# A change to a kernel

A Trainium2 kernel in raw Bass. Each change is traced through the code before it is run; then its result is given, and at the end why.

## The inputs

From the reference program:

~~~python
D_MODEL = 1024
BATCH = 1
SEQ = 512
DEPTH = 2
CHUNK = 128
SGU_GROUPS = 8
SGU_WIDTH = D_MODEL
SGU_GROUP_DIM = SGU_WIDTH // SGU_GROUPS
SB_HEADS = 8
SB_HEAD_DIM = 128
SB_WIDTH = SB_HEADS * SB_HEAD_DIM
Q_BLOCK = 128
D_FF = 4 * D_MODEL
CONV_WIDTH = 3
N_MOD = 6
EPS = 1e-6
IN_COLS = 2 * SGU_WIDTH + 3 * SB_WIDTH + 2 * D_MODEL
kernel_name = "hybrid_sgu_stickbreaking_convffn_trunk"
_drawn_inputs = setup_inputs
def setup_inputs(seed: int = 0) -> dict:
    key = jax.random.key(seed)
    ks = jax.random.split(key, 20)
    L, D = DEPTH, D_MODEL
    nrm = lambda k, shape, sc: jax.random.normal(k, shape, jnp.float32) * sc
    return {
        "x": nrm(ks[0], (BATCH, SEQ, D), 1.0),
        "c": nrm(ks[1], (BATCH, D), 1.0),
        "w_ada": nrm(ks[2], (L, D, N_MOD * D), 0.1 * D ** -0.5),
        "b_ada": nrm(ks[3], (L, N_MOD * D), 0.05),
        "g_pre_mix": 1.0 + nrm(ks[4], (L, D), 0.05),
        "g_post_mix": 1.0 + nrm(ks[5], (L, D), 0.05),
        "g_pre_ffn": 1.0 + nrm(ks[6], (L, D), 0.05),
        "g_post_ffn": 1.0 + nrm(ks[7], (L, D), 0.05),
        "w_in": nrm(ks[8], (L, D, IN_COLS), D ** -0.5),
        "g_sgu": 1.0 + nrm(ks[9], (L, SGU_WIDTH), 0.05),
        "w_spatial": nrm(ks[10], (L, SGU_GROUPS, CHUNK, CHUNK), CHUNK ** -0.5),
        "b_spatial": 1.0 + nrm(ks[11], (L, SGU_GROUPS, CHUNK), 0.1),
        "w_a_out": nrm(ks[12], (L, SGU_WIDTH, D), SGU_WIDTH ** -0.5),
        "w_b_out": nrm(ks[13], (L, SB_WIDTH, D), SB_WIDTH ** -0.5),
        "w_o": nrm(ks[14], (L, D, D), D ** -0.5),
        "w_up": nrm(ks[15], (L, D, 2 * D_FF), D ** -0.5),
        "conv_w": nrm(ks[16], (L, CONV_WIDTH, 2 * D_FF), CONV_WIDTH ** -0.5),
        "conv_b": nrm(ks[17], (L, 2 * D_FF), 0.02),
        "w_down": nrm(ks[18], (L, D_FF, D), D_FF ** -0.5),
    }
def setup_inputs(seed=0):
    import zlib
    import numpy as np
    out = dict(_drawn_inputs(seed))
    spreads = {}
    factors = {}
    for name, (base, spread) in spreads.items():
        noise = np.random.default_rng([zlib.crc32(name.encode()), seed]).standard_normal(out[name].shape)
        drawn = base * np.exp(spread * noise) if base else spread * noise
        out[name] = __import__('jax').numpy.asarray(drawn.astype(out[name].dtype))
    for name, factor in factors.items():
        out[name] = (out[name] * factor).astype(out[name].dtype)
    return out
~~~

## The kernel

This version passes the check below. Parts that the changes do not touch are left out, as marked.

~~~python
from contextlib import ExitStack
import concourse.bass as bass
from concourse import mybir
F32 = mybir.dt.float32
F32R = mybir.dt.float32r
BF16 = mybir.dt.bfloat16
ALU = mybir.AluOpType
ACT = mybir.ActivationFunctionType
P = 128
D = 1024
S = 512
DEPTH = 2
KT = D // P
NC = S // P
HEADS = 8
DFF = 4 * D
QUARTERS = 4
# ... lines 18 to 23 stand in the diff
U_GA = U_HEAD + 4 * HEADS
U_GB = U_GA + KT
U_O = U_GB + 2 * KT
U_FFN = U_O + KT
UPQ = PAIRS // QUARTERS
FQ = 2 * UPQ + KT
# ... lines 30 to 36 stand in the diff
C_GPREF = 64
C_GPOSTF = 72
C_GSGU = 80
C_CB = 88
C_CW = C_CB + 2 * PAIRS
COLS = C_CW + 3 * 2 * PAIRS
SHIFT_M, SCALE_M, GATE_M, SHIFT_F, SCALE_F, GATE_F = (8 * i for i in range(6))
MODS = 48
# ... lines 45 to 50 stand in the diff
    with ExitStack() as ctx:
        def sb(name, shape, dt=F32):
            return ctx.enter_context(nc.sbuf_tensor(name, shape, dt))
        def sem(name):
            return ctx.enter_context(nc.semaphore(name))
        X = sb("X", [P, KT, S])
        HH, HL = sb("HH", [P, KT, S], F32R), sb("HL", [P, KT, S], F32R)
        AH, AL = sb("AH", [P, KT, S], F32R), sb("AL", [P, KT, S], F32R)
        OH, OL = sb("OH", [P, KT, S], F32R), sb("OL", [P, KT, S], F32R)
        M = sb("M", [P, KT, S])
        raw = sb("raw", [P, RAW, D])
        WH, WL = sb("WH", [P, RING, KT, P], F32R), sb("WL", [P, RING, KT, P], F32R)
        SC = sb("SC", [P, 14 * S], F32R)
        T = sb("T", [P, 5, S])
        ada = sb("ada", [P, D])
# ... lines 66 to 73 stand in the diff
        tmp_tri = sb("tmp_tri", [P, P])
        ntri, nones = sb("ntri", [P, P], F32R), sb("nones", [P, P], F32R)
        strict, negm = sb("strict", [P, P], BF16), sb("negm", [P, P], BF16)
        stats = sb("stats", [P, NC, 2, 6])
# ... lines 78 to 82 left out
        ATH = {j: SPH[0] if j == 0 else SC[:, 2560 + off[j] - S:2560 + off[j] - S + n_keys(j)] for j in range(NC)}
        ATL = {j: SPL[0] if j == 0 else SC[:, 3328 + off[j] - S:3328 + off[j] - S + n_keys(j)] for j in range(NC)}
        QH, QL, KH, KL, VH, VL = (SC[:, 4096 + S * i:4096 + S * (i + 1)] for i in range(6))
# ... lines 86 to 104 stand in the diff
        ln_var, ln_root, vn_ready = sem("ln_var"), sem("ln_root"), sem("vn_ready")
        u_gelu, f_done, a_ready = sem("u_gelu"), sem("f_done"), sem("a_ready")
        q_evac, k_evac, vb_evac, ao_evac = sem("q_evac"), sem("k_evac"), sem("vb_evac"), sem("ao_evac")
# ... lines 108 to 112 left out
        gb_sig, merged = sem("gb_sig"), sem("merged")
        wo_sq, wo_evac, wo_acc = sem("wo_sq"), sem("wo_evac"), sem("wo_acc")
        tap2, conved, gelued, g_ready = sem("tap2"), sem("conved"), sem("gelued"), sem("g_ready")
        dn_added, dn_sq, dn_acc = sem("dn_added"), sem("dn_sq"), sem("dn_acc")
        out_landed = sem("out_landed")
        act_stage, dve_stage, pe_stage = sem("act_stage"), sem("dve_stage"), sem("pe_stage")
        block = ctx.enter_context(nc.Block())
        def next_layer(l, size, k):
            return nc.s_assert_within(l * size + k + size, size, DEPTH * size - 1,
                                      skip_runtime_bounds_check_because="only where l + 1 is a layer")
        def col(l, c):
# ... lines 124 to 134 stand in the diff
            with sp.Fori(0, (DEPTH * UNITS - RAW) // RAW) as i:
                for s in range(RAW):
# ... lines 137 to 143 stand in the diff
        def _(pool):
            nc.gpsimd.memset(ones[:, :], 1.0).then_inc(pool_consts, 1)
# ... lines 146 to 150 left out
            with pool.Fori(0, DEPTH * UNITS // RING) as i:
                for s in range(RING):
                    pool.wait_ge(w_hi, i * RING + (s + 1))
                    nc.gpsimd.tensor_tensor(WL[:, s].rearrange("p k n -> p (k n)"), raw[:, s % RAW],
                                            WH[:, s].rearrange("p k n -> p (k n)").bitcast(F32),
# ... lines 156 to 195 stand in the diff
            act.wait_ge(c_landed, 16)
# ... lines 197 to 228 stand in the diff
                        act.wait_ge(arg_masked, l * 32 + h * 4 + (NC - j))
                        if j < 2:
                            act.wait_ge(attn_ready, l * 32 + h * 4 + (NC - j - 2))
                        nc.scalar.activation(T[:, 3 + j % 2, 0:n_keys(j)], ps[4 + j][:, 0:n_keys(j)],
# ... lines 233 to 256 stand in the diff
                        e = T[:, 3 + j % 2, 0:n]
                        act.wait_ge(z_done, l * 32 + h * 4 + (NC - j))
# ... lines 259 to 265 left out
                        act.drain()
                        nc.scalar.activation(e, e, ACT.Ln, bias=1.0).then_inc(ln1p, 1)
# ... lines 268 to 279 stand in the diff
                    if u == 1:
                        exps(HEADS - 1, (1, 0))
                    if u >= 2:
                        for v in (0, 1, 2) if u == 2 else (u,):
                            if v >= 4:
                                act.wait_ge(ga_used, l * KT + v - 4 + 1 + 4)
                            if v == 3:
# ... lines 287 to 316 stand in the diff
                    nc.scalar.activation(T[:, s], ps[s][:, :], ACT.Identity, scale=col(l, tile + (C_CW + 4 * PAIRS)),
                                         bias=col(l, tile + C_CB)).then_inc(tap2, 1)
                def quarter(q, last):
# ... lines 320 to 328 stand in the diff
                                    act.wait_ge(ada_used, l * ADA_USES + k + (ADA_IN + 2))
                                    act.dma_start(ada[:, :], w_ada[bass.ds(next_layer(l, MODS, k), 1)].rearrange(
                                        "o p n -> (o p) n")).then_inc(ada_landed, 16)
                            if s % 2:
# ... lines 333 to 357 stand in the diff
                dve.wait_ge(unit_done, l * UNITS + i * 4 + (base + s + 1 + RING))
            def hi_lo(hi, lo, src, done):
# ... lines 360 to 362 left out
            def ada_unit(l, j):
                dve.wait_ge(ada_landed, l * MODS * 16 + (j + 1) * 16)
                nc.vector.tensor_tensor_reduce(out=ada[:, :], in0=ada[:, :], in1=cact[:, :], scale=1.0, scalar=0.0,
                                               op0=ALU.mult, op1=ALU.add, accum_out=acc[:, 0:1]).then_inc(ada_used, 1)
                dve.drain()
# ... lines 368 to 411 stand in the diff
            nc.vector.tensor_scalar(nones[:, :], ones[:, :], -1.0, None, ALU.mult)
            nc.vector.tensor_scalar(strict[:, :], tmp_tri[:, :], -1.0, 1.0, ALU.mult, ALU.add)
            nc.vector.tensor_scalar(negm[:, :], tmp_tri[:, :], -1e30, None, ALU.mult).then_inc(dve_consts, 1)
# ... lines 415 to 431 stand in the diff
            dve.sem_inc(q_split, 1)
            dve.sem_inc(k_split, 1)
            dve.sem_inc(o_split, 1)
# ... lines 435 to 437 left out
            dve.sem_inc(wo_acc, 2)
            dve.sem_inc(conved, 4)
            dve.sem_inc(g_ready, 2)
# ... lines 441 to 449 stand in the diff
                ws = T[:, 3:5].rearrange("p a b -> p (a b)").rearrange("p (g t) -> p g t", g=KT)
                nc.vector.tensor_tensor(ws, ws, tmp_tri[:, :].unsqueeze(1).to_broadcast([P, KT, P]), ALU.mult)
                dve.drain()
                hi_lo(WSH, WSL, T[:, 3:5].rearrange("p a b -> p (a b)"), ws_split)
                dve.drain()
                with dve.Fori(0, KT // 4) as i:
# ... lines 456 to 467 stand in the diff
                ins.then_inc(ln_var, 1)
                dve.wait_ge(ln_root, l + 1)
# ... lines 470 to 552 left out
                with dve.Fori(0, KT // 2) as i:
                    for s in (1, 3):
# ... lines 555 to 562 left out
                        hi_lo(AH[:, bass.ds(g, 1)].rearrange("p o t -> p (o t)"),
# ... lines 564 to 581 stand in the diff
                        for s in range(4):
                            tile = q * UPQ + i * 2 + (s // 2 + PAIRS * (s % 2))
# ... lines 584 to 599 left out
                            if s == 3:
                                with dve.If(l < DEPTH - 1):
                                    k = q * (UPQ // 2) + i
                                    dve.wait_ge(ada_landed, (l * MODS + k + (ADA_IN + 1)) * 16)
                                    nc.vector.tensor_tensor_reduce(
                                        out=ada[:, :], in0=ada[:, :], in1=cact[:, :], scale=1.0, scalar=0.0,
                                        op0=ALU.mult, op1=ALU.add, accum_out=acc[:, 0:1]).then_inc(ada_used, 1)
                                    dve.drain()
# ... lines 608 to 677 stand in the diff
                        pe.wait_ge(a_ready, l * KT + g - 1 + 4)
                    for c in range(NC):
                        last = mm3(ps[4 + g % 2][:, c * P:(c + 1) * P], AH[:, g, c * P:(c + 1) * P],
                                   AL[:, g, c * P:(c + 1) * P], WSH[:, g * P:(g + 1) * P],
# ... lines 682 to 689 stand in the diff
                    if u == 3:
                        pe.wait_ge(vn_ready, l * NC + NC)
# ... lines 692 to 767 left out
                pe.sem_inc(pe_stage, 1)
                with pe.Fori(0, KT // 2) as i:
# ... lines 770 to 795 stand in the diff
    from concourse.bass_utils import run_bass_kernel_spmd as run
# ... lines 797 to 804 left out
    a_out, b_out, w_o, up = flat(a["w_a_out"]), flat(a["w_b_out"]), flat(a["w_o"]), flat(a["w_up"])
    pair = lambda *w: np.stack(w, axis=2).reshape(L, -1, P, KT * P)
    up = pair(up[:, :PAIRS], up[:, PAIRS:])
# ... lines 808 to 833 left out
~~~

## The check

Each version is built for the chip and then run in the instruction-level simulator with its race detector on. The run must end, and the outputs must be finite and agree with the reference within bounds. A version can fail by a data race, a semaphore race, a deadlock, NaN or inf, wrong values, a read of memory that it has not written, or a refusal by the build. The simulator fills memory that was never written with NaN and refuses most reads of bytes that still belong to an earlier tile.

## Change 1, to the kernel above

~~~diff
--- before.py
+++ after.py
@@ -18,6 +18,7 @@
 PAIRS = DFF // P
 SCALE = float(P) ** -0.5
 EPS = 1e-6
+HALF = S // 2
 U_V = 0
 U_U = U_V + KT
 U_HEAD = U_U + KT
@@ -30,7 +31,11 @@
 UNITS = U_FFN + QUARTERS * FQ
 RING = 4
 RAW = 2
-AHEAD = 2
+DN_ITEMS = (QUARTERS - 1) * KT + 12
+def wo_item(k):
+    if k < 4:
+        return k, slice(0, S)
+    return 4 + k % 4, half(0 if k < 8 else 1)
 C_BADA = 0
 C_GPREM = 48
 C_GPOSTM = 56
@@ -45,6 +50,8 @@
 ADA_FIRST = 16
 ADA_IN = MODS - ADA_FIRST
 ADA_USES = ADA_IN + 1 + ADA_FIRST
+def half(hf):
+    return slice(hf * HALF, (hf + 1) * HALF)
 def n_keys(j):
     return S - P * j
 def build(nc, xT, cvec, w_stream, w_ada, cols_d, w_sp, b_sp, outT):
@@ -66,8 +73,8 @@
         cact = sb("cact", [P, D])
         cols = sb("cols", [P, DEPTH * COLS])
         mod = sb("mod", [P, DEPTH * MODS])
-        acc = sb("acc", [P, 4])
-        coef = sb("coef", [P, 2, KT])
+        acc = sb("acc", [P, ADA_FIRST])
+        coef = sb("coef", [P, 3, KT])
         eps = sb("eps", [P, 1])
         ident = sb("ident", [P, P])
         ones = sb("ones", [P, P])
@@ -86,19 +93,20 @@
         WSH, WSL = SC[:, 0:D], SC[:, D:2 * D]
         M_tok = M[:, :, :].rearrange("p m t -> p (m t)").rearrange("p (c d) -> p c d", c=NC)
         ADA0 = [T[:, 0:2].rearrange("p a b -> p (a b)"), T[:, 3:5].rearrange("p a b -> p (a b)"), ada[:, :]]
+        Y_BANKS, X_BANKS = (6, 5), (7, 6)
         GA_BANKS = (0, 1, 2, 4)
         GB_BANKS = (5, 6, 7, 3)
         ps = [ctx.enter_context(nc.psum_tensor(f"ps{i}", [P, S], F32)) for i in range(8)]
         w_landed = [sem(f"w_landed{i}") for i in range(RAW)]
         w_hi, w_split, unit_done = sem("w_hi"), sem("w_split"), sem("unit_done")
+        half_done = sem("half_done")
         x_landed, cols_landed, c_landed = sem("x_landed"), sem("cols_landed"), sem("c_landed")
-        ada_landed, ada_used, ada_bias = sem("ada_landed"), sem("ada_used"), sem("ada_bias")
+        ada_landed, ada_used, ada_first = sem("ada_landed"), sem("ada_used"), sem("ada_first")
         ada0_landed = [sem(f"ada0_landed{i}") for i in range(3)]
         c_ready = sem("c_ready")
         bsp_landed, ws_landed = sem("bsp_landed"), sem("ws_landed")
         pool_consts, dve_consts = sem("pool_consts"), sem("dve_consts")
         ws_split = sem("ws_split")
-        coef_ready = sem("coef_ready")
         xsq, xsum, xroot, xnorm, h_hi, h_ready = (sem(n) for n in ("xsq", "xsum", "xroot", "xnorm", "h_hi", "h_ready"))
         y_sumsq, y_sum, y_root, x_new = (sem(n) for n in ("y_sumsq", "y_sum", "y_root", "x_new"))
         v_gelu, v_tr, v_copied = sem("v_gelu"), sem("v_tr"), sem("v_copied")
@@ -124,11 +132,12 @@
             return cols[:, bass.ds(l * COLS + c, 1)]
         @block.sync
         def _(sp):
-            sp.dma_start(X[:, :, :], xT).then_inc(x_landed, 16)
             for k in range(ADA_FIRST):
                 if k >= 3:
-                    sp.wait_ge(ada_bias, k - 2)
+                    sp.wait_ge(ada_first, k - 2)
                 sp.dma_start(ADA0[k % 3], w_ada[k]).then_inc(ada0_landed[k % 3], 16)
+                if k == 2:
+                    sp.dma_start(X[:, :, :], xT).then_inc(x_landed, 16)
                 if k == 8:
                     for n in range(RAW):
                         sp.dma_start(raw[:, n], w_stream[n]).then_inc(w_landed[n], 16)
@@ -137,7 +146,7 @@
                     sp.wait_ge(w_split, i * RAW + (s + 1))
                     sp.dma_start(raw[:, s], w_stream[bass.ds(i * RAW + (s + RAW), 1)].rearrange("o p n -> (o p) n")
                                  ).then_inc(w_landed[s], 16)
-            sp.wait_ge(x_new, (DEPTH * 2 + 1) * KT)
+            sp.wait_ge(x_new, (DEPTH * 2 + 1) * 2 * KT)
             sp.dma_start(outT, X[:, :, :]).then_inc(out_landed, 16)
             sp.wait_ge(out_landed, 16)
         @block.gpsimd
@@ -156,40 +165,42 @@
                                             ALU.subtract).then_inc(w_split, 1)
         @block.scalar
         def _(act):
-            def split(l, n, s):
-                act.wait_ge(w_landed[s % RAW], (l * (UNITS // 2) + n // 2 + 1) * 16 if isinstance(n, int)
-                            else (l * (UNITS // 2) + n[0] * 2 + (n[1] // 2 + 1)) * 16)
-                act.wait_ge(unit_done, l * UNITS + n + 1 if isinstance(n, int)
-                            else l * UNITS + n[0] * 4 + (n[1] + 1))
-                nc.scalar.activation(WH[:, s].rearrange("p k n -> p (k n)"), raw[:, s % RAW],
+            def split(l, i, n):
+                act.wait_ge(w_landed[n % RAW], (l * (UNITS // RAW) + i * (RING // RAW) + (n // RAW + 1)) * 16)
+                act.wait_ge(unit_done, l * UNITS + i * RING + (n + 1))
+                nc.scalar.activation(WH[:, n % RING].rearrange("p k n -> p (k n)"), raw[:, n % RAW],
                                      ACT.Copy).then_inc(w_hi, 1)
             def ahead(l, i, base, s):
-                split(l, (i, base + s + AHEAD), (s + AHEAD) % RING)
+                split(l, i, base + s + RING)
             def ready(l, i, base, s):
                 act.wait_ge(unit_done, l * UNITS + i * 4 + (base + s + 1 + RING))
             def load_ada(l, j):
                 act.wait_ge(ada_used, l * ADA_USES + j + 2)
                 act.dma_start(ada[:, :], w_ada[bass.ds(l * MODS + (j + ADA_FIRST), 1)].rearrange("o p n -> (o p) n")
                               ).then_inc(ada_landed, 16)
-            def squares(l, which):
-                n = 2 * l + which
+            def square(n, hf, ms):
+                for m in ms:
+                    act.wait_ge(x_new, (n * 2 + hf) * KT + (m + 1))
+                    nc.scalar.activation(M[:, m, half(hf)], X[:, m, half(hf)], ACT.Square).then_inc(xsq, 1)
+            def root(bank, hf, summed, rooted, count):
+                act.wait_ge(summed, count)
+                b = ps[bank][:, half(hf)]
+                nc.scalar.activation(b, b, ACT.Sqrt, bias=eps[:, 0:1], scale=1.0 / D).then_inc(rooted, 1)
+            def x_root(n, hf):
+                root(X_BANKS[hf], hf, xsum, xroot, n * 2 + (hf + 1))
+            def y_root_of(n, hf):
+                root(Y_BANKS[hf], hf, y_sum, y_root, n * 2 + (hf + 1))
+            def shifted(n, hf):
                 for m in range(KT):
-                    act.wait_ge(x_new, n * KT + m + 1)
-                    nc.scalar.activation(M[:, m], X[:, m], ACT.Square).then_inc(xsq, 1)
-                act.wait_ge(xsum, n + 1)
-                nc.scalar.activation(ps[7][:, :], ps[7][:, :], ACT.Sqrt, bias=eps[:, 0:1], scale=1.0 / D
-                                     ).then_inc(xroot, 1)
-            def shifted(l, which):
-                n = 2 * l + which
-                shift = SHIFT_F if which else SHIFT_M
-                for m in range(KT):
-                    act.wait_ge(xnorm, n * KT + m + 1)
-                    nc.scalar.activation(HH[:, m], M[:, m], ACT.Identity,
-                                         bias=mod[:, bass.ds(l * MODS + shift + m, 1)]).then_inc(h_hi, 1)
-            def post_root(n):
-                act.wait_ge(y_sum, n + 1)
-                nc.scalar.activation(ps[6][:, :], ps[6][:, :], ACT.Sqrt, bias=eps[:, 0:1], scale=1.0 / D
-                                     ).then_inc(y_root, 1)
+                    act.wait_ge(xnorm, (n * 2 + hf) * KT + (m + 1))
+                    nc.scalar.activation(HH[:, m, half(hf)], M[:, m, half(hf)], ACT.Identity,
+                                         bias=coef[:, 2, m:m + 1]).then_inc(h_hi, 1)
+            def begin_layer(l):
+                for n in range(RING):
+                    split(l, 0, n)
+                square(2 * l, 0, range(KT))
+                x_root(2 * l, 0)
+                shifted(2 * l, 0)
             act.sem_inc(wo_evac, 2)
             act.dma_start(cact[:, :], cvec.to_broadcast([P, D])).then_inc(c_landed, 16)
             act.dma_start(cols[:, :], cols_d).then_inc(cols_landed, 16)
@@ -197,32 +208,34 @@
             nc.scalar.activation(cact[:, :], cact[:, :], ACT.Silu).then_inc(c_ready, 1)
             act.wait_ge(dve_consts, 1)
             act.sem_inc(act_stage, 1)
+            act.wait_ge(ada_first, ADA_FIRST)
+            begin_layer(0)
+            act.sem_inc(act_stage, 1)
             with act.Fori(0, DEPTH) as l:
-                squares(l, 0)
+                square(2 * l, 1, range(KT))
+                x_root(2 * l, 1)
+                shifted(2 * l, 1)
                 act.wait_ge(ada_used, l * ADA_USES + 1)
                 act.dma_start(ada[:, :], b_sp[bass.ds(l, 1)].to_broadcast([P, D])).then_inc(bsp_landed, 16)
                 act.dma_start(T[:, 3:5], w_sp[bass.ds(l, 1)].rearrange("o p n -> (o p) n").rearrange(
                     "p (a b) -> p a b", a=2)).then_inc(ws_landed, 16)
-                for n in range(AHEAD):
-                    split(l, n, n)
-                shifted(l, 0)
                 with act.Fori(0, KT // 4) as i:
                     for s in range(4):
-                        ahead(l, i, U_V, s)
                         ready(l, i, U_V, s)
                         act.wait_ge(v_tr, l * KT + i * 4 + (s + 1))
                         if s == 3:
                             act.wait_ge(ws_split, l + 1)
-                        nc.scalar.activation(T[:, s], ps[s % 2][:, :], ACT.Gelu).then_inc(v_gelu, 1)
+                        nc.scalar.activation(T[:, s], ps[s][:, :], ACT.Gelu).then_inc(v_gelu, 1)
+                        ahead(l, i, U_V, s)
                 act.wait_ge(ln_var, l + 1)
                 nc.scalar.activation(rstd[:, :], mv[:, :, 1], ACT.Sqrt, bias=eps[:, 0:1]).then_inc(ln_root, 1)
                 with act.Fori(0, KT // 4) as i:
                     for s in range(4):
-                        ahead(l, i, U_U, s)
                         ready(l, i, U_U, s)
                         act.wait_ge(v_tr, l * KT + (s + 1 + KT))
                         act.wait_ge(a_ready, l * KT + i * 4 + (s + 1))
                         nc.scalar.activation(T[:, s], ps[s][:, :], ACT.Gelu).then_inc(u_gelu, 1)
+                        ahead(l, i, U_U, s)
                 nc.scalar.preload_act_table_set("natural_log_exp_and_others")
                 def exps(h, js):
                     for j in js:
@@ -233,24 +246,23 @@
                                              ACT.Exp).then_inc(attn32, 1)
                 def head(h, first):
                     base = U_HEAD
-                    ahead(l, h, base, 0)
                     ready(l, h, base, 0)
                     act.wait_ge(q_split, l * HEADS + h + 1)
                     nc.scalar.activation(T[:, 0], ps[0][:, :], ACT.Copy, scale=SCALE).then_inc(q_evac, 1)
+                    ahead(l, h, base, 0)
                     load_ada(l, h * 2)
                     if not first:
                         exps(h - 1, (3, 2))
-                    ahead(l, h, base, 1)
                     ready(l, h, base, 1)
                     act.wait_ge(k_split, l * HEADS + h + 1)
                     nc.scalar.activation(T[:, 1], ps[1][:, :], ACT.Copy).then_inc(k_evac, 1)
+                    ahead(l, h, base, 1)
                     if not first:
                         exps(h - 1, (1, 0))
-                    ahead(l, h, base, 2)
                     ready(l, h, base, 2)
                     act.wait_ge(vb_tr, l * HEADS + h + 1)
                     nc.scalar.activation(T[:, 2], ps[0][:, :], ACT.Copy).then_inc(vb_evac, 1)
-                    ahead(l, h, base, 3)
+                    ahead(l, h, base, 2)
                     load_ada(l, h * 2 + 1)
                     for j in (3, 2, 1, 0):
                         n = n_keys(j)
@@ -268,12 +280,12 @@
                     ready(l, h, base, 3)
                     nc.scalar.activation(M[:, bass.ds(h, 1)].rearrange("p o t -> p (o t)"), ps[1][:, :],
                                          ACT.Copy).then_inc(ao_evac, 1)
+                    ahead(l, h, base, 3)
                 act.wait_ge(a_ready, l * KT + (KT + 2))
                 head(0, True)
                 with act.Fori(1, HEADS) as h:
                     head(h, False)
                 for u in range(KT):
-                    ahead(l, u // 4, U_GA, u % 4)
                     ready(l, u // 4, U_GA, u % 4)
                     if u == 0:
                         exps(HEADS - 1, (3, 2))
@@ -287,30 +299,43 @@
                                 act.wait_ge(attn_ready, l * 32 + 32)
                             nc.scalar.activation(T[:, v % 4], ps[GA_BANKS[v % 4]][:, :], ACT.Sigmoid
                                                  ).then_inc(ga_sig, 1)
+                    ahead(l, u // 4, U_GA, u % 4)
                 act.wait_ge(ga_used, l * KT + (KT + 4))
                 act.sem_inc(act_stage, 1)
                 with act.Fori(0, KT // 2) as i:
                     for s in range(4):
-                        ahead(l, i, U_GB, s)
                         if s % 2 == 0:
                             ready(l, i, U_GB, s)
                             act.wait_ge(merged, l * KT + i * 2 + (s // 2 + 1))
                             nc.scalar.activation(T[:, s], ps[GB_BANKS[s]][:, :], ACT.Sigmoid).then_inc(gb_sig, 1)
+                        ahead(l, i, U_GB, s)
                         load_ada(l, i * 4 + (2 * HEADS + s))
                 nc.scalar.preload_act_table(ACT.Sqrt)
                 act.wait_ge(merged, l * KT + (KT + 2))
-                act.sem_inc(act_stage, 1)
-                with act.Fori(0, KT // 4) as i:
-                    for s in range(4):
-                        ahead(l, i, U_O, s)
-                        ready(l, i, U_O, s)
-                        act.wait_ge(wo_acc, l * KT + i * 4 + (s + 1))
-                        nc.scalar.activation(T[:, s % 2], ps[s % 2][:, :], ACT.Square).then_inc(wo_sq, 1)
-                        nc.scalar.activation(M[:, bass.ds(i * 4 + s, 1)].rearrange("p o t -> p (o t)"),
-                                             ps[s % 2][:, :], ACT.Copy).then_inc(wo_evac, 1)
-                post_root(2 * l)
-                squares(l, 1)
-                shifted(l, 1)
+                def wo_out(k):
+                    u, cols_ = wo_item(k)
+                    if 4 <= k < 8:
+                        act.wait_ge(half_done, l * 8 + (k - 4 + 1))
+                    else:
+                        ready(l, u // 4, U_O, u % 4)
+                    act.wait_ge(wo_acc, l * 12 + (k + 1))
+                    nc.scalar.activation(T[:, k % 2, cols_], ps[k % 2][:, cols_], ACT.Square).then_inc(wo_sq, 1)
+                    nc.scalar.activation(M[:, u, cols_], ps[k % 2][:, cols_], ACT.Copy).then_inc(wo_evac, 1)
+                    if not 4 <= k < 8:
+                        ahead(l, u // 4, U_O, u % 4)
+                for k in range(8):
+                    wo_out(k)
+                y_root_of(2 * l, 0)
+                for k, ms in ((8, (0,)), (9, (1, 2)), (10, (3, 4)), (11, ())):
+                    wo_out(k)
+                    square(2 * l + 1, 0, ms)
+                y_root_of(2 * l, 1)
+                square(2 * l + 1, 0, (5, 6, 7))
+                x_root(2 * l + 1, 0)
+                shifted(2 * l + 1, 0)
+                square(2 * l + 1, 1, range(KT))
+                x_root(2 * l + 1, 1)
+                shifted(2 * l + 1, 1)
                 def tap(l, q, i, s):
                     tile = q * UPQ + i * 2 + (s // 2 + PAIRS * (s % 2))
                     act.wait_ge(g_ready, (l * QUARTERS + q) * UPQ + i * 2 + (s // 2 + 1))
@@ -320,9 +345,9 @@
                     with act.Fori(0, UPQ // 2) as i:
                         for s in range(4):
                             n = q * (FQ // 4) + i
-                            ahead(l, n, U_FFN, s)
                             ready(l, n, U_FFN, s)
                             tap(l, q, i, s)
+                            ahead(l, n, U_FFN, s)
                             if s == 0:
                                 with act.If(l < DEPTH - 1):
                                     k = q * (UPQ // 2) + i
@@ -333,25 +358,31 @@
                                 act.wait_ge(conved, ((l * QUARTERS + q) * UPQ + i * 2) * 2 + (s + 4))
                                 nc.scalar.activation(T[:, s - 1], T[:, s - 1], ACT.Gelu_apprx_tanh
                                                      ).then_inc(gelued, 1)
-                    if last:
-                        nc.scalar.preload_act_table(ACT.Sqrt)
-                    for i in range(KT // 4):
-                        for s in range(4):
-                            n = q * (FQ // 4) + (2 * UPQ // 4 + i)
-                            if not last or 4 * i + s + AHEAD < KT:
-                                ahead(l, n, U_FFN, s)
-                            if last:
-                                m = 4 * i + s
-                                act.wait_ge(dn_added, l * KT * QUARTERS + (QUARTERS - 1) * KT + m + 1 + 2)
-                                act.wait_ge(dn_acc, l * KT + m + 1)
-                                nc.scalar.activation(T[:, s % 2], M[:, m], ACT.Square).then_inc(dn_sq, 1)
+                    if not last:
+                        for i in range(KT // 4):
+                            for s in range(4):
+                                ahead(l, q * (FQ // 4) + (2 * UPQ // 4 + i), U_FFN, s)
+                def dn_square(k):
+                    u, cols_ = wo_item(k)
+                    act.wait_ge(dn_added, l * DN_ITEMS + (DN_ITEMS - 12 + k + 1 + 2))
+                    act.wait_ge(dn_acc, l * 12 + (k + 1))
+                    nc.scalar.activation(T[:, k % 2, cols_], M[:, u, cols_], ACT.Square).then_inc(dn_sq, 1)
                 act.wait_ge(g_ready, l * PAIRS + 2)
                 act.sem_inc(act_stage, 1)
                 with act.Fori(0, QUARTERS - 1) as q:
                     quarter(q, False)
                 act.wait_ge(g_ready, (l + 1) * PAIRS + 2 - UPQ)
                 quarter(QUARTERS - 1, True)
-                post_root(2 * l + 1)
+                nc.scalar.preload_act_table(ACT.Sqrt)
+                for k in range(12):
+                    dn_square(k)
+                    if k < 4:
+                        ahead(l, (QUARTERS - 1) * (FQ // 4) + 2 * UPQ // 4, U_FFN, k)
+                    if k == 8:
+                        y_root_of(2 * l + 1, 0)
+                y_root_of(2 * l + 1, 1)
+                with act.If(l < DEPTH - 1):
+                    begin_layer(l + 1)
         @block.vector
         def _(dve):
             def ready(l, i, base, s):
@@ -368,44 +399,45 @@
                 nc.vector.tensor_tensor(mod[:, bass.ds(l * MODS + j + ADA_FIRST, 1)], acc[:, 0:1],
                                         col(l, j + (C_BADA + ADA_FIRST)), ALU.add)
                 dve.drain()
-            def modulation(l, which):
-                sc, g = (SCALE_F, C_GPREF) if which else (SCALE_M, C_GPREM)
-                nc.vector.scalar_tensor_tensor(out=coef[:, 0], in0=mod[:, bass.ds(l * MODS + sc, KT)], scalar=1.0,
-                                               in1=cols[:, bass.ds(l * COLS + g, KT)], op0=ALU.add,
-                                               op1=ALU.mult).then_inc(coef_ready, 1)
-            def norm(l, which):
-                n = 2 * l + which
-                shift = SHIFT_F if which else SHIFT_M
+            def modulation(sh, sc, g):
+                nc.vector.tensor_copy(coef[:, 2], mod[:, bass.ds(sh, KT)])
+                nc.vector.scalar_tensor_tensor(out=coef[:, 0], in0=mod[:, bass.ds(sc, KT)], scalar=1.0,
+                                               in1=cols[:, bass.ds(g, KT)], op0=ALU.add, op1=ALU.mult)
+                dve.drain()
+            def reciprocal(bank, hf, rooted, count):
+                dve.wait_ge(rooted, count)
+                nc.vector.reciprocal(ps[bank][:, half(hf)], ps[bank][:, half(hf)])
+                dve.drain()
+            def norm(n, hf):
+                t = half(hf)
                 def low(m):
-                    dve.wait_ge(h_hi, n * KT + m + 1)
-                    nc.vector.scalar_tensor_tensor(out=HL[:, m], in0=M[:, m],
-                                                   scalar=mod[:, bass.ds(l * MODS + shift + m, 1)],
-                                                   in1=HH[:, m].bitcast(F32), op0=ALU.add, op1=ALU.subtract
+                    dve.wait_ge(h_hi, (n * 2 + hf) * KT + (m + 1))
+                    nc.vector.scalar_tensor_tensor(out=HL[:, m, t], in0=M[:, m, t],
+                                                   scalar=coef[:, 2, m:m + 1],
+                                                   in1=HH[:, m, t].bitcast(F32), op0=ALU.add, op1=ALU.subtract
                                                    ).then_inc(h_ready, 1)
-                dve.wait_ge(xroot, n + 1)
-                nc.vector.reciprocal(ps[7][:, :], ps[7][:, :])
-                dve.drain()
+                reciprocal(X_BANKS[hf], hf, xroot, n * 2 + (hf + 1))
                 for m in range(KT):
-                    nc.vector.scalar_tensor_tensor(out=M[:, m], in0=X[:, m], scalar=coef[:, 0, m:m + 1],
-                                                   in1=ps[7][:, :], op0=ALU.mult, op1=ALU.mult).then_inc(xnorm, 1)
+                    nc.vector.scalar_tensor_tensor(out=M[:, m, t], in0=X[:, m, t], scalar=coef[:, 0, m:m + 1],
+                                                   in1=ps[X_BANKS[hf]][:, t], op0=ALU.mult, op1=ALU.mult
+                                                   ).then_inc(xnorm, 1)
                     if m:
                         low(m - 1)
                 low(KT - 1)
                 dve.drain()
-            def post(l, which):
+            def post_coef(l, which):
                 gate, g = (GATE_F, C_GPOSTF) if which else (GATE_M, C_GPOSTM)
                 nc.vector.scalar_tensor_tensor(out=coef[:, 1], in0=mod[:, bass.ds(l * MODS + gate, KT)], scalar=1.0,
                                                in1=cols[:, bass.ds(l * COLS + g, KT)], op0=ALU.add, op1=ALU.mult)
-                dve.wait_ge(y_root, 2 * l + which + 1)
-                nc.vector.reciprocal(ps[6][:, :], ps[6][:, :])
-                dve.drain()
-                for m in range(KT + 1):
-                    if m < KT:
-                        nc.vector.scalar_tensor_tensor(out=M[:, m], in0=M[:, m], scalar=coef[:, 1, m:m + 1],
-                                                       in1=ps[6][:, :], op0=ALU.mult, op1=ALU.mult)
-                    if m:
-                        nc.vector.tensor_tensor(X[:, m - 1], X[:, m - 1], M[:, m - 1], ALU.add).then_inc(x_new, 1)
-                    dve.drain()
+                dve.drain()
+            def post(hf, ms):
+                t = half(hf)
+                for m in ms:
+                    nc.vector.scalar_tensor_tensor(out=M[:, m, t], in0=M[:, m, t], scalar=coef[:, 1, m:m + 1],
+                                                   in1=ps[Y_BANKS[hf]][:, t], op0=ALU.mult, op1=ALU.mult)
+                dve.drain()
+                for m in ms:
+                    nc.vector.tensor_tensor(X[:, m, t], X[:, m, t], M[:, m, t], ALU.add).then_inc(x_new, 1)
             dve.wait_ge(pool_consts, 2)
             nc.vector.memset(eps[:, :], EPS)
             nc.vector.tensor_scalar(ntri[:, :], tmp_tri[:, :], -1.0, None, ALU.mult)
@@ -415,17 +447,18 @@
             dve.drain()
             dve.wait_ge(cols_landed, 16)
             dve.wait_ge(x_landed, 16)
-            dve.sem_inc(x_new, KT)
+            dve.sem_inc(x_new, 2 * KT)
             dve.wait_ge(c_ready, 1)
             for k in range(ADA_FIRST):
                 dve.wait_ge(ada0_landed[k % 3], 16 * (k // 3 + 1))
                 nc.vector.tensor_tensor_reduce(out=ADA0[k % 3], in0=ADA0[k % 3], in1=cact[:, :], scale=1.0,
                                                scalar=0.0, op0=ALU.mult, op1=ALU.add,
-                                               accum_out=acc[:, 0:1])
-                dve.drain()
-                nc.vector.tensor_tensor(mod[:, k:k + 1], acc[:, 0:1], cols[:, C_BADA + k:C_BADA + k + 1],
-                                        ALU.add).then_inc(ada_bias, 1)
-                dve.drain()
+                                               accum_out=acc[:, k:k + 1]).then_inc(ada_first, 1)
+            dve.drain()
+            nc.vector.tensor_tensor(mod[:, 0:ADA_FIRST], acc[:, :], cols[:, C_BADA:C_BADA + ADA_FIRST], ALU.add)
+            dve.drain()
+            modulation(SHIFT_M, SCALE_M, C_GPREM)
+            norm(0, 0)
             dve.sem_inc(ada_used, 1)
             dve.sem_inc(v_copied, 2)
             dve.sem_inc(a_ready, 4)
@@ -441,9 +474,10 @@
             dve.sem_inc(dn_added, 2)
             dve.sem_inc(dn_acc, 2)
             with dve.Fori(0, DEPTH) as l:
-                modulation(l, 0)
-                dve.drain()
-                norm(l, 0)
+                with dve.If(l > 0):
+                    for m in range(0, KT, 2):
+                        post(1, (m, m + 1))
+                norm(2 * l, 1)
                 dve.wait_ge(ws_landed, l * 16 + 16)
                 nc.vector.tensor_tensor(tmp_tri[:, :], strict[:, :], ident[:, :], ALU.add)
                 dve.drain()
@@ -456,12 +490,12 @@
                     for s in range(4):
                         dve.wait_ge(v_tr, l * KT + i * 4 + (s + 1 + 4))
                         nc.vector.tensor_copy(M_tok[:, :, bass.ds((i * 4 + s) * P, P)],
-                                              ps[2 + s % 2][:, :].rearrange("p (c d) -> p c d", c=NC)
+                                              ps[4 + s % 2][:, :].rearrange("p (c d) -> p c d", c=NC)
                                               ).then_inc(v_copied, 1)
                 dve.drain()
                 for c in range(NC):
-                    for half in range(2):
-                        nc.vector.bn_stats(stats[:, c, half], M_tok[:, c, half * S:(half + 1) * S])
+                    for part in range(2):
+                        nc.vector.bn_stats(stats[:, c, part], M_tok[:, c, part * S:(part + 1) * S])
                 dve.drain()
                 for c in range(NC):
                     ins = nc.vector.bn_aggr(mv[:, c], stats[:, c])
@@ -564,18 +598,32 @@
                               AL[:, bass.ds(g, 1)].rearrange("p o t -> p (o t)"), T[:, s - 1], merged)
                         ada_unit(l, i * 4 + (2 * HEADS + s - 1))
                         ada_unit(l, i * 4 + (2 * HEADS + s))
-                modulation(l, 1)
+                modulation(l * MODS + SHIFT_F, l * MODS + SCALE_F, l * COLS + C_GPREF)
+                post_coef(l, 0)
                 nc.vector.memset(T[:, 2], 0.0)
                 dve.drain()
-                with dve.Fori(0, KT // 4) as i:
-                    for s in range(4):
-                        dve.wait_ge(wo_sq, l * KT + i * 4 + (s + 1))
-                        nc.vector.tensor_tensor(T[:, 2], T[:, 2], T[:, s % 2], ALU.add).then_inc(wo_acc, 1)
-                        dve.drain()
+                def add_squares(k, squared, added):
+                    _, cols_ = wo_item(k)
+                    dve.wait_ge(squared, l * 12 + (k + 1))
+                    nc.vector.tensor_tensor(T[:, 2, cols_], T[:, 2, cols_], T[:, k % 2, cols_], ALU.add
+                                            ).then_inc(added, 1)
+                    dve.drain()
+                for k in range(8):
+                    add_squares(k, wo_sq, wo_acc)
                 dve.drain().then_inc(y_sumsq, 1)
-                dve.wait_ge(wo_evac, l * KT + KT + 2)
-                post(l, 0)
-                norm(l, 1)
+                dve.wait_ge(wo_evac, l * 12 + 8 + 2)
+                reciprocal(Y_BANKS[0], 0, y_root, 4 * l + 1)
+                for k in range(8, 12):
+                    add_squares(k, wo_sq, wo_acc)
+                    if k == 11:
+                        dve.drain().then_inc(y_sumsq, 1)
+                    post(0, (2 * k - 16, 2 * k - 15))
+                dve.wait_ge(wo_evac, l * 12 + 12 + 2)
+                reciprocal(Y_BANKS[1], 1, y_root, 4 * l + 2)
+                norm(2 * l + 1, 0)
+                for m in range(0, KT, 2):
+                    post(1, (m, m + 1))
+                norm(2 * l + 1, 1)
                 nc.vector.memset(M[:, :, :], 0.0)
                 def quarter(q, last):
                     with dve.Fori(0, UPQ // 2) as i:
@@ -608,70 +656,102 @@
                                     nc.vector.tensor_tensor(mod[:, bass.ds(next_layer(l, MODS, k), 1)], acc[:, 0:1],
                                                             cols[:, bass.ds(next_layer(l, COLS, k + C_BADA), 1)], ALU.add)
                                     dve.drain()
-                    if last:
-                        nc.vector.memset(T[:, 2], 0.0)
                     dve.drain()
-                    for m in range(KT):
-                        n = q * (FQ // 4) + (2 * UPQ // 4 + m // 4)
-                        ready(l, n, U_FFN, m % 4)
-                        nc.vector.tensor_tensor(M[:, m], M[:, m], ps[4 + m % 2][:, :], ALU.add).then_inc(dn_added, 1)
-                        if last:
-                            dve.wait_ge(dn_sq, l * KT + m + 1)
-                            nc.vector.tensor_tensor(T[:, 2], T[:, 2], T[:, m % 2], ALU.add).then_inc(dn_acc, 1)
-                            dve.drain()
-                    dve.drain()
+                    if not last:
+                        for m in range(KT):
+                            n = q * (FQ // 4) + (2 * UPQ // 4 + m // 4)
+                            ready(l, n, U_FFN, m % 4)
+                            nc.vector.tensor_tensor(M[:, m], M[:, m], ps[4 + m % 2][:, :], ALU.add
+                                                    ).then_inc(dn_added, 1)
+                        dve.drain()
+                def dn_add(k):
+                    u, cols_ = wo_item(k)
+                    if 4 <= k < 8:
+                        dve.wait_ge(half_done, l * 8 + (k + 1))
+                    else:
+                        ready(l, (QUARTERS - 1) * (FQ // 4) + (2 * UPQ // 4 + u // 4), U_FFN, u % 4)
+                    nc.vector.tensor_tensor(M[:, u, cols_], M[:, u, cols_], ps[4 + k % 2][:, cols_], ALU.add
+                                            ).then_inc(dn_added, 1)
                 with dve.Fori(0, QUARTERS - 1) as q:
                     quarter(q, False)
                 quarter(QUARTERS - 1, True)
+                nc.vector.memset(T[:, 2], 0.0)
+                post_coef(l, 1)
+                for k in range(8):
+                    dn_add(k)
+                    add_squares(k, dn_sq, dn_acc)
                 dve.drain().then_inc(y_sumsq, 1)
-                post(l, 1)
+                for k in range(8, 12):
+                    dn_add(k)
+                    if k == 8:
+                        add_squares(k, dn_sq, dn_acc)
+                        reciprocal(Y_BANKS[0], 0, y_root, 4 * l + 3)
+                    post(0, (2 * k - 16, 2 * k - 15))
+                    if k > 8:
+                        add_squares(k, dn_sq, dn_acc)
+                dve.drain().then_inc(y_sumsq, 1)
+                reciprocal(Y_BANKS[1], 1, y_root, 4 * l + 4)
+                with dve.If(l < DEPTH - 1):
+                    modulation(next_layer(l, MODS, SHIFT_M), next_layer(l, MODS, SCALE_M),
+                               next_layer(l, COLS, C_GPREM))
+                    norm(2 * l + 2, 0)
+                with dve.Else():
+                    for m in range(0, KT, 2):
+                        post(1, (m, m + 1))
         @block.tensor
         def _(pe):
             def mm3(out, wh, wl, xh, xl, start, stop):
                 nc.tensor.matmul(out, wh, xh, start=start, stop=False)
                 nc.tensor.matmul(out, wh, xl, start=False, stop=False)
                 return nc.tensor.matmul(out, wl, xh, start=False, stop=stop)
-            def unit(l, i, base, s, bank, src, tiles=None):
+            def unit(l, i, base, s, bank, src, tiles=None, part=None):
+                t = slice(0, S) if part is None else half(part)
                 pe.wait_ge(w_split, l * UNITS + i * 4 + (base + s + 1))
                 for k in range(KT):
                     if tiles:
                         pe.wait_ge(tiles[0], tiles[1] + (k + 1))
-                    last = mm3(ps[bank][:, :], WH[:, s, k], WL[:, s, k], src[0][:, k], src[1][:, k],
+                    last = mm3(ps[bank][:, t], WH[:, s, k], WL[:, s, k], src[0][:, k, t], src[1][:, k, t],
                                k == 0, k == KT - 1)
-                last.then_inc(unit_done, 1)
+                last.then_inc(half_done if part == 0 else unit_done, 1)
             H, A, O = (HH, HL), (AH, AL), (OH, OL)
-            def norm_sum(l, which):
-                n = 2 * l + which
-                for m in range(KT):
-                    pe.wait_ge(xsq, n * KT + m + 1)
-                    last = nc.tensor.matmul(ps[7][:, :], ones[:, :], M[:, m], start=m == 0, stop=m == KT - 1)
-                last.then_inc(xsum, 1)
-                pe.sem_inc(pe_stage, 1)
-            def post_sum(n):
-                pe.wait_ge(y_sumsq, n + 1)
-                nc.tensor.matmul(ps[6][:, :], ones[:, :], T[:, 2], start=True, stop=True).then_inc(y_sum, 1)
+            def x_sum(n, hf, ms):
+                for m in ms:
+                    pe.wait_ge(xsq, (n * 2 + hf) * KT + (m + 1))
+                    last = nc.tensor.matmul(ps[X_BANKS[hf]][:, half(hf)], ones[:, :], M[:, m, half(hf)],
+                                            start=m == 0, stop=m == KT - 1)
+                if m == KT - 1:
+                    last.then_inc(xsum, 1)
+            def y_sum_of(n, hf):
+                pe.wait_ge(y_sumsq, n * 2 + (hf + 1))
+                nc.tensor.matmul(ps[Y_BANKS[hf]][:, half(hf)], ones[:, :], T[:, 2, half(hf)], start=True, stop=True
+                                 ).then_inc(y_sum, 1)
             pe.sem_inc(unit_done, RING)
             pe.sem_inc(v_tr, 4)
             pe.sem_inc(vb_tr, 1)
             pe.wait_ge(dve_consts, 1)
+            x_sum(0, 0, range(KT))
             pe.sem_inc(pe_stage, 1)
             with pe.Fori(0, DEPTH) as l:
-                norm_sum(l, 0)
                 def v_transpose(i, s):
                     pe.wait_ge(v_gelu, l * KT + i * 4 + (s + 1))
                     pe.wait_ge(v_copied, l * KT + i * 4 + (s + 1))
                     for c in range(NC):
-                        last = nc.tensor.transpose(ps[2 + s % 2][:, c * P:(c + 1) * P], T[:, s, c * P:(c + 1) * P],
+                        last = nc.tensor.transpose(ps[4 + s % 2][:, c * P:(c + 1) * P], T[:, s, c * P:(c + 1) * P],
                                                    ident[:, :])
                     last.then_inc(v_tr, 1)
-                with pe.Fori(0, KT // 4) as i:
-                    unit(l, i, U_V, 0, 0, H, (h_ready, 2 * l * KT))
-                    unit(l, i, U_V, 1, 1, H)
-                    v_transpose(i, 0)
-                    unit(l, i, U_V, 2, 0, H)
-                    v_transpose(i, 1)
-                    unit(l, i, U_V, 3, 1, H)
-                    v_transpose(i, 2)
+                def first_half(base, n):
+                    for s in range(4):
+                        unit(l, 0, base, s, s, H, None if s else (h_ready, n * 2 * KT), 0)
+                    x_sum(n, 1, range(KT))
+                first_half(U_V, 2 * l)
+                for i in range(KT // 4):
+                    for s in range(4):
+                        if i:
+                            unit(l, i, U_V, s, s, H)
+                        else:
+                            unit(l, i, U_V, s, s, H, None if s else (h_ready, (4 * l + 1) * KT), 1)
+                        if s:
+                            v_transpose(i, s - 1)
                     v_transpose(i, 3)
                 def spatial(g):
                     if g >= 2:
@@ -682,8 +762,6 @@
                                    WSL[:, g * P:(g + 1) * P], True, True)
                     last.then_inc(f_done, 1)
                 for u in range(KT):
-                    if u == 2:
-                        pe.wait_ge(v_copied, l * KT + KT + 2)
                     if u >= 4:
                         pe.wait_ge(u_gelu, l * KT + u - 3)
                     unit(l, u // 4, U_U, u % 4, u % 4, H)
@@ -770,26 +848,48 @@
                     for s in range(4):
                         pe.wait_ge(merged, l * KT + i * 2 + (s // 2 + 1))
                         unit(l, i, U_GB, s, GB_BANKS[s], O if s % 2 else H)
-                with pe.Fori(0, KT // 4) as i:
+                for k in range(12):
+                    u, _ = wo_item(k)
+                    pe.wait_ge(wo_evac, l * 12 + (k + 1))
+                    unit(l, u // 4, U_O, u % 4, k % 2, A, None if k else (merged, l * KT + 2),
+                         None if k < 4 else k // 8)
+                    if k == 8:
+                        y_sum_of(2 * l, 0)
+                x_sum(2 * l + 1, 0, range(6))
+                y_sum_of(2 * l, 1)
+                x_sum(2 * l + 1, 0, (6, 7))
+                def up(q, i, part=None):
                     for s in range(4):
-                        pe.wait_ge(wo_evac, l * KT + i * 4 + (s + 1))
-                        unit(l, i, U_O, s, s % 2, A, None if s else (merged, l * KT + 2))
-                post_sum(2 * l)
-                norm_sum(l, 1)
-                def quarter(q):
+                        pe.wait_ge(conved, ((l * QUARTERS + q) * UPQ + i * 2) * 2 + (s + 1))
+                        unit(l, q * (FQ // 4) + i, U_FFN, s, s, H,
+                             None if s or part is None else (h_ready, ((2 * l + 1) * 2 + part) * KT), part)
+                def down(q, k, added, part=None):
+                    u = k if part is None else 4 + k % 4
+                    pe.wait_ge(dn_added, l * DN_ITEMS + added + (k + 1))
+                    unit(l, q * (FQ // 4) + (2 * UPQ // 4 + u // 4), U_FFN, u % 4, 4 + k % 2, O,
+                         None if k else (g_ready, (l * QUARTERS + q) * UPQ + 2), part)
+                up(0, 0, 0)
+                x_sum(2 * l + 1, 1, range(KT))
+                up(0, 0, 1)
+                pe.sem_inc(pe_stage, 1)
+                with pe.Fori(1, UPQ // 2) as i:
+                    up(0, i)
+                for k in range(KT):
+                    down(0, k, 0)
+                with pe.Fori(1, QUARTERS - 1) as q:
                     with pe.Fori(0, UPQ // 2) as i:
-                        for s in range(4):
-                            pe.wait_ge(conved, ((l * QUARTERS + q) * UPQ + i * 2) * 2 + (s + 1))
-                            unit(l, q * (FQ // 4) + i, U_FFN, s, s, H,
-                                 None if s else (h_ready, (2 * l + 1) * KT))
-                    with pe.Fori(0, KT // 4) as i:
-                        for s in range(4):
-                            pe.wait_ge(dn_added, (l * QUARTERS + q) * KT + i * 4 + (s + 1))
-                            unit(l, q * (FQ // 4) + 2 * UPQ // 4 + i, U_FFN, s, 4 + s % 2, O,
-                                 None if s else (g_ready, (l * QUARTERS + q) * UPQ + 2))
-                with pe.Fori(0, QUARTERS) as q:
-                    quarter(q)
-                post_sum(2 * l + 1)
+                        up(q, i)
+                    for k in range(KT):
+                        down(q, k, q * KT)
+                with pe.Fori(0, UPQ // 2) as i:
+                    up(QUARTERS - 1, i)
+                for k in range(12):
+                    down(QUARTERS - 1, k, (QUARTERS - 1) * KT, None if k < 4 else k // 8)
+                    if k == 8:
+                        y_sum_of(2 * l + 1, 0)
+                y_sum_of(2 * l + 1, 1)
+                with pe.If(l < DEPTH - 1):
+                    x_sum(2 * l + 2, 0, range(KT))
 def kernel(**inputs):
     import numpy as np
     import concourse.bacc as bacc
~~~

### Trace

1. The diff in order.
- Constants: `HALF`, `half(hf)`, `wo_item(k)` (12 items: 4 full width, 4 first halves, 4 second halves) and `DN_ITEMS` = 36; `AHEAD` goes.
- Buffers: `acc` grows to 16 columns, `coef` to 3 rows. `Y_BANKS`=(6,5), `X_BANKS`=(7,6). New semaphores `half_done`, `ada_first`; `ada_bias` and `coef_ready` go.
- SP: X loads after the third ada tile; the final wait becomes `x_new` 80.
- ACT: `split` runs RING units ahead, after each evacuation; squares, roots and shifts go by halves; `begin_layer`; `wo_out` over 12 items; `dn_square` over 12.
- DVE: batched first modulation; `norm`, `post`, `reciprocal` by halves; `add_squares`, `dn_add`.
- PE: `unit` takes `part`; part 0 increments `half_done`, anything else `unit_done`. `first_half`, V transposes in banks 4 and 5, 12 output items, `up(0,0,0/1)`, 12 last down items.

2. Startup. Does SP starve? k=3 waits `ada_first` 1 and k=15 waits 13; DVE increments once per reduce on tiles 0 to 15, and each reduce waits its own landing semaphore (tile 15 is on semaphore 0 at 96). `acc[:, k:k+1]` columns are distinct and a `dve.drain()` precedes the batched add. X is issued after tile 2, while DVE waits `x_landed` before its first reduce; tiles 0 to 2 need no `ada_first`, so there is no cycle.

3. First norm. `dve.sem_inc(x_new, 2 * KT)` gives 16. `square(0,0)` waits 1 to 8 and `square(0,1)` waits 9 to 16. PE `x_sum(0,0)` fills ps[7] columns 0:256, ACT roots after `xsum` 1, DVE takes the reciprocal after `xroot` 1. `modulation` writes `coef[:, 2]`, drains, and ACT reads it only after `xnorm`. Ordered.

4. Weight ring. `split(l, i, n)` for n=4 waits `unit_done` 5: the initial 4 plus unit 0, whose slot 0 is overwritten. `w_landed[0]` is awaited at 48, which is its third load. `begin_layer` splits units 0 to 3 with counts 1 to 4 met at once, and SP refills `raw` after `w_split`. In `wo_out`, k=0..3 splits units 4 to 7 of U_O and k=8..11 the first four FFN units; each has just awaited its unit. The split of PE's next unit never waits for that unit. No cycle here.

5. V phase. `first_half` calls `unit(l, 0, base, s, s, H, ..., 0)` for s=0..3, writing columns 0:256 of ps[0] to ps[3]; the second halves follow, s=0 waiting `h_ready` from 9 upward. The second half's `start=True` clears bits of the whole bank, but the Trainium skill's PSUM page says data stay, and the first half has finished accumulating. ACT's `ready(l, i, U_V, s)` waits `unit_done` 5+s, given by part 1 only. For i=1, unit s=0 overwrites ps[0] after `v_transpose(0, 0)` awaited `v_gelu`. The removed `v_copied` wait at u=2 protected ps[2] and ps[3]; the transposes now use 4 and 5, and `spatial` writes those after `vn_ready`, which follows the copies on DVE. Closed.

6. What is `half_done` after the V phase? The line is `last.then_inc(half_done if part == 0 else unit_done, 1)`, and the four calls of `first_half` pass part 0. So layer 0 leaves the V phase with `half_done` = 4. No decrement or clear is printed.

7. Output projection, l=0. PE runs k=0..3 with part None and increments `unit_done`; k=4..7 has part `k // 8` = 0 and takes `half_done` from 4 to 5, 6, 7, 8. ACT for k=4 waits `half_done, l * 8 + (k - 4 + 1)` = 1. k=5 waits 2, k=6 waits 3, k=7 waits 4. All four are already met by the V phase. Is the read ordered after the matmuls in some other way?

8. ACT's other wait at k=4 is `wo_acc` ≥ 5. DVE starts it at 2 and adds one per `add_squares`, so items 0, 1 and 2 suffice. Those depend on `wo_sq` of items 0 to 2, made by ACT from units 0 to 2. ACT's own `ready` at k=3 shows only that U_O unit 3 is done. PE starts unit 4 into `ps[0][:, 0:256]` after `wo_evac` ≥ 5, i.e. after item 2 is evacuated, and after unit 3 in its own order. Neither path says that unit 4's last matmul has completed.

9. The schedule at k=4: unit 3 completes and PE moves to the 24 matmuls of unit 4, each 256 columns wide. ACT wakes on unit 3, handles item 3 from ps[1] with a Square, a Copy and the `ahead` split, then reads `ps[0][:, 0:256]` as soon as `wo_acc` reaches 5. DVE's add of item 2 normally precedes this. The Square and Copy of item 4 are therefore unordered with the PE writes of item 4 in the same bank and columns. The Trainium skill's PSUM page also makes a ScalarE read beside a TensorE write in one bank and quadrant a collision. Even if the timing kept them apart, no semaphore edge joins the matmul to the read.

10. Could the stale `half_done` be a semaphore race instead? Every increment is by PE in its program order, and nothing clears it, so the value sequence is determined; the wait is simply met by an earlier increment than intended. The resulting hazard is on PSUM memory.

11. Remaining places. `up(0, 0, 0)` adds four more to `half_done`, so before the last down items it is 12; `dn_add` waits 5 to 8 in layer 0 and is also passed early, reading ps[4] and ps[5] beside the matmuls. In total `half_done` rises 16 a layer against an assumed 8, confirming that `first_half` and `up` were not counted. Layer 1 waits are looser still.

12. Other counts: `wo_evac` and `wo_acc` go 12 per layer with 2 initial; `dn_added` gives 24+12 = 36 = `DN_ITEMS`; `x_new` ends at 16 + 4·16 = 80. `y_sumsq` has four increments per layer, matching `n*2+(hf+1)`. At layer end both ACT and PE enter the next half 0 under the `l < DEPTH - 1` condition, as DVE does. These agree, so no deadlock appears ahead of the output projection. Waits on the stage semaphores, if any, are in left-out lines.

13. Weighing: the first fault met is in layer 0 at `wo_out(4)`, where the wait for `half_done` 1 is satisfied by `first_half` and ACT reads ps[0] without order after PE's writes. It is missing on every schedule. The same fault in `dn_add` comes later. Wrong values would follow, but the race detector should report the PSUM data race first.

Verdict before the run: it fails with a data race (chance of passing: 3 in 100).

### Result

The version failed with a data race.

~~~text
PsumBankConflict: PSUM bank conflict (core 0): Activation READ(ps0) and the earlier PE WRITE(ps0) both use PSUM bank 0, partitions 0-31, and nothing orders them: the earlier instruction is PE instruction #2470 and engine Activation is only synchronized with PE instructions through #2448.
Prior Instruction I-5437 :  PE Matmult out=[dt.float32@ps0_set:[[512, 128], [1, 256]]] in=[dt.float32r@AH_set+3584:[[4096, 128], [1, 256]], dt.float32r@WH_set+896:[[4096, 128], [1, 128]]] start_tensor_calc=False stop_tensor_calc=False tile_size=(128, 128) tile_position=(0, 0) 
Current Instruction I-994 : ACT Activation wait:S[wo_acc]>=R[Activation_tmp_991] out=[dt.float32@T_set:[[2560, 128], [1, 256]]] in=[dt.float32@ps0_set:[[512, 128], [1, 256]], 0, 1, 0] func=ActivationFunctionType.Square  update:S[wo_sq]++1
~~~

## Trying a fix

Steps 6, 7 and 11 hold: ACT I-994 reads ps0 on a stale `half_done`, synchronized through PE #2448, before #2470. The waits need offsets 4 and 12, stride 16. Separately, PE's `range(6)` needs a sixth `xsq`, but ACT makes five before `y_root_of(2 * l, 1)`: a hidden deadlock.

~~~diff
--- before.py
+++ after.py
@@ -316,5 +316,5 @@
                     u, cols_ = wo_item(k)
                     if 4 <= k < 8:
-                        act.wait_ge(half_done, l * 8 + (k - 4 + 1))
+                        act.wait_ge(half_done, l * 16 + (k + 1))
                     else:
                         ready(l, u // 4, U_O, u % 4)
@@ -668,5 +668,5 @@
                     u, cols_ = wo_item(k)
                     if 4 <= k < 8:
-                        dve.wait_ge(half_done, l * 8 + (k + 1))
+                        dve.wait_ge(half_done, l * 16 + (k + 9))
                     else:
                         ready(l, (QUARTERS - 1) * (FQ // 4) + (2 * UPQ // 4 + u // 4), U_FFN, u % 4)
@@ -856,7 +856,7 @@
                     if k == 8:
                         y_sum_of(2 * l, 0)
-                x_sum(2 * l + 1, 0, range(6))
+                x_sum(2 * l + 1, 0, range(5))
                 y_sum_of(2 * l, 1)
-                x_sum(2 * l + 1, 0, (6, 7))
+                x_sum(2 * l + 1, 0, (5, 6, 7))
                 def up(q, i, part=None):
                     for s in range(4):
~~~

Layer 0 now waits for 5 to 8 in `wo_out` and 13 to 16 in `dn_add`, and layer 1 adds 16, so each read follows its own matmul. Exact waits would expose the cycle: ACT squares tiles 0 to 4, then awaits the `y_sum` that PE issued only after tile 5. `range(5)` breaks it, and `(5, 6, 7)` still finishes the sum. Bank reuse and the other counts agree; left-out lines remain the risk. Chance of passing: 84 in 100.

The patched version passed the check.

The patched version passed, so the simulator meets neither the conflict nor the deadlock; it was not run on a chip. The patch cures both. All twelve items and both halves stay, and only the sixth square's matmul moves behind `y_sum_of(2 * l, 1)`. The `dn_add` hunk and the `x_sum` hunk were not run alone, so the code, not a run, argues for each. No other place to mend shows.

## Why change 1 failed

A wait for at least a count orders a read after a matmul only if no earlier increments can meet it; this follows from the code. Before the change every unit incremented `unit_done`, and ACT and DVE awaited each item through `ready`, whose count covers every unit of the layer. `half_done` is a new count, of which the waits assumed half.

The second rule concerns waits in a cycle. PE put a wait for the sixth square before `y_sum_of(2 * l, 1)`, while ACT made that square only after `y_root_of(2 * l, 1)`, which waits for that sum. No run showed this deadlock; it follows from the printed order.

The bank rule is in the message and on the Trainium skill's PSUM page. That page reports a ScalarE read beside a TensorE write in one bank and quadrant as a collision returning wrong data, so on a chip this read could return wrong data.

The trace in hindsight. The forecast was right. Steps 6 to 9 decided it, and the message settles the pair. The second site, named in step 11, never showed in a run; the patched version corrects it.

The trace missed the deadlock between PE's `range(6)` and ACT's five squares, which the first fault hid. Step 12 matched totals, which cannot show this. The try found it from the code before any run reached it. In step 5 the place of the `spatial` calls rested on left-out lines.

To carry over. When one helper increments a new semaphore from several phases, sum its increments over a whole layer in program order and check each wait against the value just before its own unit. Where work is interleaved across two engines, compare the order of waits as well as the totals.
